# A change to a kernel

A Trainium2 kernel in Tile. Each change is traced through the code before it is run; then its result is given, and at the end why.

## The inputs

From the reference program:

~~~python
D_MODEL = 1024
BATCH = 1
SEQ = 512
DEPTH = 2
GRID_W = 64
CTX_LEN = 256
Q_BLOCK = 128
ROPE_BASE = 10000.0
LN_EPS = 1e-5
RMS_EPS = 1e-6
MLA_HEADS = 8
MLA_Q_RANK = 256
MLA_KV_RANK = 128
MLA_NOPE_DIM = 64
MLA_ROPE_DIM = 32
MLA_V_DIM = 64
MLA_SCALE = (MLA_NOPE_DIM + MLA_ROPE_DIM) ** -0.5
HG_HEADS = 4
HG_KEY_DIM = 128
HG_VAL_DIM = 128
HG_CHUNK = 64
HG_SCALE = HG_KEY_DIM ** -0.5
DIFF_HEADS = 4
DIFF_HEAD_DIM = 64
DIFF_V_DIM = 2 * DIFF_HEAD_DIM
DIFF_SCALE = DIFF_HEAD_DIM ** -0.5
BRANCH_WIDTH = 512
N_BRANCHES = 3
FF_HIDDEN = -(-8 * D_MODEL // (3 * 256)) * 256
DEEPNORM_ALPHA = (2 * DEPTH) ** 0.25
DEEPNORM_BETA = (8 * DEPTH) ** -0.25
IN_SPLITS = (
    MLA_Q_RANK, MLA_KV_RANK, MLA_ROPE_DIM,
    HG_HEADS * HG_KEY_DIM, HG_HEADS * HG_KEY_DIM,
    HG_HEADS * HG_KEY_DIM, HG_HEADS * HG_VAL_DIM,
    HG_HEADS * HG_VAL_DIM,
    DIFF_HEADS * 2 * DIFF_HEAD_DIM, DIFF_HEADS * 2 * DIFF_HEAD_DIM, DIFF_HEADS * DIFF_V_DIM,
)
~~~

The reference program's inputs, by name, type and shape:

~~~text
x: float32 [1, 512, 1024]
c: float32 [1, 1024]
ctx: float32 [1, 256, 1024]
c_ctx: float32 [1024]
w_mod: float32 [2, 1024, 6144]
b_mod: float32 [2, 6144]
w_in: float32 [2, 1024, 4512]
mla_q_norm: float32 [2, 256]
mla_kv_norm: float32 [2, 128]
w_uq: float32 [2, 256, 768]
w_ukv: float32 [2, 128, 1024]
hg_lb_logits: float32 [2, 2, 512]
hg_norm: float32 [2, 128]
diff_lambda: float32 [2, 4, 64]
diff_subln: float32 [2, 128]
w_branch: float32 [2, 3, 512, 1024]
w_gate: float32 [2, 3, 1024, 1024]
b_gate: float32 [2, 3, 1024]
w_o: float32 [2, 1024, 1024]
ln1_g: float32 [2, 1024]
ln1_b: float32 [2, 1024]
w_ff1: float32 [2, 1024, 5632]
w_ff2: float32 [2, 2816, 1024]
ln2_g: float32 [2, 1024]
ln2_b: float32 [2, 1024]
~~~

## The kernel

This version passes the check below. Parts that the changes do not touch are left out, as marked.

~~~python
import math
from contextlib import ExitStack
import numpy as np
import concourse.bass as bass
import concourse.tile as tile
from concourse import mybir
from concourse._compat import with_exitstack
F32 = mybir.dt.float32
F32R = mybir.dt.float32r
U8 = mybir.dt.uint8
AF = mybir.ActivationFunctionType
ALU = mybir.AluOpType
AX = mybir.AxisListType
P = 128
D = 1024
NK = 8
TX, TC, T = 512, 256, 768
XO = TC
DEPTH = 2
FF = 2816
NFF = FF // P
LN_EPS, RMS_EPS = 1e-5, 1e-6
ALPHA = (2 * DEPTH) ** 0.25
MLA_SCALE = 96 ** -0.5
DIFF_SCALE = 64 ** -0.5
HG_SCALE = 128 ** -0.5
NLEV = 7
O_HQ, O_FF, O_FB, O_HI, O_HG, O_DQ, O_DK, O_DV = 416, 928, 1440, 1952, 2464, 2976, 3488, 4000
GX, GC = (XO, TX), (0, TC)
XT = [2, 3, 4, 5]
CT = [0, 1]
def mmcost(n):
    return max(n, 250) * 0.000422
def rope_tables(rot):
    rows, gw = TX // 64, 64
    row, col = np.meshgrid(np.arange(rows, dtype=np.float32), np.arange(gw, dtype=np.float32), indexing="ij")
    nf = rot // 4
    inv = (np.float32(10000.0) ** (-np.arange(nf, dtype=np.float32) / np.float32(nf))).astype(np.float32)
    ang = np.concatenate([row.reshape(-1, 1) * inv, col.reshape(-1, 1) * inv], axis=-1).astype(np.float32)
    return np.cos(ang).astype(np.float32), np.sin(ang).astype(np.float32)
def const_arrays():
# ... lines 42 to 47 left out
        same = (i[:, None] // (2 * b)) == (i[None, :] // (2 * b))
# ... lines 49 to 65 left out
    out["k_rope_m"] = (rm * np.float32(MLA_SCALE)).astype(np.float32)
    rk = np.zeros((P, 4, 2, 32), np.float32)
    c4, s4 = c.reshape(4, P, 16), s.reshape(4, P, 16)
    for t in range(4):
        rk[:, t, 0, :16] = c4[t]
        rk[:, t, 0, 16:] = c4[t]
        rk[:, t, 1, :16] = -s4[t]
        rk[:, t, 1, 16:] = s4[t]
    out["k_rope_k"] = rk.reshape(P, 4 * 64)
    sel = np.zeros((5, 2), np.float32)
    for j in range(2):
# ... lines 77 to 84 left out
    def __init__(self, clock, eng):
        self.clock, self.eng = clock, eng
    def __getattr__(self, op):
        def call(*a, **k):
            self.clock.note(self.eng, op, a, k)
            return getattr(getattr(self.clock.nc, self.eng), op)(*a, **k)
        return call
class Clock:
    def __init__(self, nc):
        self.nc = nc
        self.at = dict(tensor=0.0, vector=0.0, scalar=0.0, gpsimd=0.0, sync=0.0, dma=0.0)
        self.wrote, self.used, self.prev, self.rings = {}, {}, {}, {}
        for e in ("tensor", "vector", "scalar", "gpsimd", "sync"):
            setattr(self, e, Port(self, e))
    def ring(self, key, bufs, tile):
        r = self.rings.setdefault(key, [])
        name = tile.tensor.name
        r.append(name)
        if len(r) > bufs:
            self.prev[name] = r[-bufs - 1]
        return tile
    @staticmethod
# ... lines 107 to 119 left out
    def over(self, log, ap, eng=None):
        t = 0.0
        ws = log.get(ap.tensor.name)
        if ws:
            for a, b in self.spans(ap):
                for x, y, e, g in ws:
                    if e > t and x <= b and a <= y and g != eng:
                        t = e
        return t
    def ready(self, *aps):
        return max(self.over(self.wrote, ap) for ap in aps)
    def freed(self, *aps):
        return max(self.over(self.used, ap) for ap in aps)
    def whole(self, name):
        return max([w[2] for w in self.used.get(name, ())], default=0.0)
    def next(self, key, bufs):
        r = self.rings.get(key, ())
        return self.whole(r[-bufs]) if len(r) >= bufs else 0.0
    def mark(self, log, ap, end, eng):
        ws = log.setdefault(ap.tensor.name, [])
        for a, b in self.spans(ap):
            ws[:] = [w for w in ws if not (a <= w[0] and w[1] <= b and w[2] <= end)]
            ws.append((a, b, end, eng))
    def note(self, eng, op, a, k):
# ... lines 144 to 158 left out
        else:
            if eng == "tensor":
                slow = op == "transpose" or n < 250 or ins[0].dtype == F32
                c, lat = max(n * (0.00084 if slow else 0.000422), 0.03) * (2 if ins[0].dtype == F32 and op != "transpose" and n < 250 else 1), 0.2
            elif eng == "vector":
                c, lat = 0.065 + n * (0.00052 if op == "tensor_copy" else 0.00065 if op == "tensor_scalar" else 0.00105), 0.15
            elif eng == "scalar":
                c, lat = 0.09 + n * 0.00083 + (0.1 if len(outs) > 1 else 0.0), 0.15
            else:
# ... lines 168 to 175 left out
class At:
    def __init__(self, t):
        self.t = t
class Need:
    def __init__(self, tok):
        self.tok = tok
class Job:
    def __init__(self, body, load=None, n=0, eng="vector", cost=0.0):
        self.body, self.load, self.n, self.eng, self.cost = body, load, n, eng, cost
        self.raw = self.hi = self.lo = None
        self.defer = self.late = False
        self.conv = None
class Kern:
    def __init__(self, ctx, tc, I, out):
        self.ctx, self.tc, self.I, self.out = ctx, tc, I, out
# ... lines 191 to 194 left out
        self.cp = ec(tc.tile_pool(name="const", bufs=1))
        self.wp = ec(tc.tile_pool(name="wp", bufs=2, reuse_waits="tile"))
        self.hp = ec(tc.tile_pool(name="hp", bufs=2, reuse_waits="tile"))
        self.sp = ec(tc.tile_pool(name="sp", bufs=22, reuse_waits="tile"))
        self.smp = ec(tc.tile_pool(name="smp", bufs=16, reuse_waits="tile"))
        self.pp = ec(tc.tile_pool(name="pp", bufs=2, space=bass.MemoryType.PSUM, reuse_waits="tile"))
        self.dp = ec(tc.tile_pool(name="dp", bufs=1, space=bass.MemoryType.DRAM))
        self.kp = self.fp = None
        self.kctx = self.fctx = None
        self.jobs, self.side, self.every, self.tick = [], [], 0, 0
        self.jpos = 0
        self.cur = None
        self.wjobs = []
        self.wload = self.wconv = 0
        self.rawout = [0, 0]
        self.loflip = 0
        self.modpost = None
        self.modq = []
        self.b1q = []
    def nm(self, s):
        self.cnt += 1
        return f"{s}{self.cnt}"
    def slab(self, dt=F32):
        return self.sp.tile([P, T], dt, tag="s", name=self.nm("s"))
    def k6(self, shape, dt=F32):
        return self.ck.ring("k", 8, self.kp.tile(shape, dt, tag="k", name=self.nm("k")))
    def sm(self, n):
        return self.smp.tile([P, n], F32, tag=f"sm{n}", bufs=12 if n <= 2 else 3, name=self.nm("sm"))
    def bank(self):
        return self.ck.ring("b", 4, self.pp.tile([P, 512], F32, tag="b", bufs=4, name=self.nm("b")))
    def sbank(self):
        return self.ck.ring("S", 2, self.pp.tile([P, 1024], F32, tag="S", bufs=2, name=self.nm("S")))
    def dram(self, shape):
        return self.dp.tile(shape, F32, name=self.nm("d"))
    def ln4(self):
        return self.fp.tile([P, D], F32, tag="ln", bufs=6, name=self.nm("ln"))
    def openF(self):
        self.fctx = ExitStack()
        self.fp = self.fctx.enter_context(self.tc.tile_pool(name=self.nm("F"), bufs=4, reuse_waits="tile"))
    def closeF(self):
        self.fctx.close()
        self.fp = None
    def openM(self):
        self.kctx = ExitStack()
        self.kp = self.kctx.enter_context(self.tc.tile_pool(name=self.nm("M"), bufs=8, reuse_waits="tile"))
    def closeM(self):
        self.kctx.close()
        self.kp = None
    def add(self, job):
        if self.side and job.load is not None and self.every:
            self.tick += 1
            while self.tick >= self.every and self.side:
                self.tick -= self.every
                j = self.side.pop(0)
                self._add(j)
                while self.side and self.side[0].load is None:
                    self._add(self.side.pop(0))
        self._add(job)
    def _add(self, job):
        self.jobs.append(job)
        if job.load is not None:
            job.widx = len(self.wjobs)
            self.wjobs.append(job)
    def flush_side(self):
        while self.side:
            self._add(self.side.pop(0))
    def pump(self):
        while self.wload < len(self.wjobs):
            j = self.wjobs[self.wload]
            if self.rawout[0] < 2:
                pool, j.rk, tag, bufs = self.wp, 0, "wr", 2
            elif j.late and self.fp is not None and self.rawout[1] < 1:
                pool, j.rk, tag, bufs = self.fp, 1, "wrf", 1
            else:
                return
            self.rawout[j.rk] += 1
            j.raw = self.ck.ring(tag, bufs, pool.tile([P, D], F32, tag=tag, bufs=bufs, name=self.nm("wr")))
            j.load(j.raw)
            self.wload += 1
    def split_w(self, hi, lo, raw, eng=None):
        nc = self.nc
        nc.scalar.copy(hi, raw)
        (eng or nc.vector).tensor_tensor(lo, raw, hi.bitcast(F32), ALU.subtract)
    def do_conv(self, upto):
        self.pump()
        while self.wconv < min(upto, len(self.wjobs)):
            j = self.wjobs[self.wconv]
            if j.conv is not None:
                j.conv(j)
                self.rawout[j.rk] -= 1
                self.wconv += 1
                self.pump()
                continue
            j.hi = self.ck.ring("wh", 3, self.wp.tile([P, D], F32R, tag="wh", bufs=3, name=self.nm("wh")))
            j.lo = self.ck.ring("wl", 3, self.wp.tile([P, D], F32R, tag="wl", bufs=3, name=self.nm("wl")))
            self.split_w(j.hi[:, :j.n], j.lo[:, :j.n], j.raw[:, :j.n], getattr(self.nc, j.eng))
            self.rawout[j.rk] -= 1
            self.wconv += 1
            self.pump()
    def dstep(self):
        if self.cur is None:
            if self.jpos >= len(self.jobs):
                return None
            job = self.jobs[self.jpos]
            self.jpos += 1
            if job.load is not None:
                self.do_conv(job.widx + 2)
            self.cur = (job, job.body(job), [0], [None], self.jpos - 1)
            self.spent = 0.0
        job, gen, n, need, _ = self.cur
        if need[0] is not None:
            if need[0] not in self.done:
                return None
            need[0] = None
        n[0] += 1
        if job.load is not None and n[0] == 2 and not job.defer:
            self.do_conv(job.widx + 3)
        try:
            r = next(gen)
        except StopIteration:
            self.cur = None
            return 0.0
        if isinstance(r, Need):
            if r.tok not in self.done:
                need[0] = r.tok
# ... lines 320 to 323 left out
    def until(self, tok):
        while tok not in self.done:
            c = self.dstep()
            assert c is not None, (tok, self.cur and self.cur[3])
    def weave(self, lgen):
        owed = 0.0
        for r in lgen:
            if isinstance(r, Need):
                self.until(r.tok)
                owed = min(owed, 0.0)
                continue
            if isinstance(r, At):
                while self.ck.at["tensor"] < r.t - 0.1 and self.dstep() is not None:
                    pass
                continue
            owed += r
            while owed > 0.3:
                c = self.dstep()
                if c is None:
                    owed = 0.0
                    break
                owed -= c
    def drain(self):
        while self.jpos < len(self.jobs) or self.cur is not None:
            c = self.dstep()
            assert c is not None, self.cur[3]
    def split(self, hi, lo, src, lo_eng=None):
        nc = self.nc
        nc.scalar.copy(hi, src)
        (lo_eng or nc.vector).tensor_tensor(lo, src, hi.bitcast(F32), ALU.subtract)
    def mm3(self, out, lh, ll, rh, rl, first, last):
        nc = self.nc
        nc.tensor.matmul(out, lh, rh, start=first, stop=False)
        nc.tensor.matmul(out, lh, rl, start=False, stop=False)
        nc.tensor.matmul(out, ll, rh, start=False, stop=last)
    def fm_body(self, nk, rhs, groups, evac, m=P, wofs=0, needs=None):
        def body(job):
            hi = job.hi[:].rearrange("p (k n) -> p k n", k=NK)
            lo = job.lo[:].rearrange("p (k n) -> p k n", k=NK)
            yield from self.fm_groups(lambda k: (hi[:, wofs + k, :m], lo[:, wofs + k, :m]), nk, rhs, groups, evac, m, needs)
        return body
# ... lines 365 to 377 left out
    def hrhs(self, h):
        hi, lo = h
        return lambda k, o, n: (hi[:, k, o:o + n], lo[:, k, o:o + n])
    def load_fm(self, w, kt):
        def load(raw):
            n = w.shape[1]
            self.nc.sync.dma_start(
                raw[:].rearrange("p (k n) -> p k n", k=NK)[:, :kt, :n], w.rearrange("(k p) n -> p k n", p=P))
        return load
    def setup(self):
        nc, I, cp = self.nc, self.I, self.cp
        self.ident = cp.tile([P, P], F32, name="ident")
        nc.sync.dma_start(self.ident[:], I["k_ident"])
        self.vec = cp.tile([P, 8], F32, name="vec")
        nc.sync.dma_start(self.vec[:], I["k_vec"])
        self.sel = cp.tile([5, 2], F32, name="sel")
        nc.sync.dma_start(self.sel[:], I["k_sel"])
        self.ab = {}
        self.mhalf = cp.tile([P, 8], F32, name="mhalf")
        nc.vector.memset(self.mhalf[:], -0.5)
        self.colv, self.mc, self.bmT = [], [], []
        for l in range(DEPTH):
# ... lines 400 to 414 left out
            bm = cp.tile([P, 48], F32, name=f"bmT{l}")
            nc.vector.tensor_copy(bm[:], ps[:, 128:176])
            self.bmT.append(bm)
            cv = cp.tile([P, 96], F32, name=f"colv{l}")
            nc.vector.tensor_copy(cv[:, :93], ps[:, :93])
            self.colv.append(cv)
            self.mc.append(cp.tile([P, 4, NK, 2], F32, name=f"mc{l}"))
# ... lines 422 to 424 left out
        ca = self.cact = cp.tile([P, 16], F32, name="cact")
        nc.vector.tensor_mul(ca[:], cv[:, 45:61], sg[:])
        self.c4 = cp.tile([P, NK, 4], F32R, name="c4")
# ... lines 428 to 434 left out
        self.e2 = cp.tile([P, 2, 2], F32R, name="e2")
        nc.scalar.copy(self.e2[:].rearrange("p a b -> p (a b)"), e2[:])
        self.grow = [self.dram([2, 2, D]) for _ in range(DEPTH)]
    def setup_late(self):
        nc, I, cp = self.nc, self.I, self.cp
        self.mask = cp.tile([P, NLEV, P], U8, name="mask")
# ... lines 441 to 445 left out
        self.rd = cp.tile([P, 2, TX], F32, name="rd")
        nc.sync.dma_start(self.rd[:].rearrange("p a b -> p (a b)"), I["k_rope_d"])
        self.rm = cp.tile([P, TX], F32, name="rm")
        nc.sync.dma_start(self.rm[:], I["k_rope_m"])
        self.rk = cp.tile([P, 4, 2, 32], F32, name="rk")
# ... lines 451 to 454 left out
        def t8(s):
            return cp.tile([P, 2, 4], F32, name=s)
# ... lines 457 to 471 left out
        for l in range(DEPTH):
            li = 0.8 - 0.6 * math.exp(-0.3 * l)
            dl = self.slab()
            nc.gpsimd.dma_start(dl[:, :256], I["diff_lambda"][l:l + 1].rearrange("o a b -> o (a b)").to_broadcast([P, 256]))
            dv = dl[:, :256].rearrange("p (a b c) -> p a b c", a=2, b=2)
            pr = dl[:, 256:384].rearrange("p (a c) -> p a c", a=2)
# ... lines 478 to 481 left out
            nl = cp.tile([P, 1], F32, name=f"nlam{l}")
# ... lines 483 to 485 left out
            sg = cp.tile([P, 1], F32, name=f"subg{l}")
            nc.vector.tensor_scalar(sg[:], self.colv[l][:, 4:5], 1.0 - li, None, ALU.mult)
            self.subg.append(sg)
    def mod_block(self, l, blk):
        nc, I = self.nc, self.I
        st = {}
        sec, half = blk // 2, blk % 2
        def post(mr):
            p2 = self.bank()
            if sec in (2, 5):
                nc.tensor.matmul(p2[:2, :], self.sel[:], mr[:5, :512], start=True, stop=True)
                gs = self.slab()
                nc.scalar.copy(gs[:2, :512], p2[:2, :])
                nc.sync.dma_start(self.grow[l][:, 0 if sec == 2 else 1, half * 512:(half + 1) * 512], gs[:2, :512])
            else:
                for q in range(4):
# ... lines 502 to 505 left out
                t4 = tv[:].rearrange("p (q e) -> p q e", q=4)
                si = {0: 0, 1: 1, 3: 2, 4: 3}[sec]
                dst = self.mc[l][:, si, half * 4:half * 4 + 4, :]
                nc.vector.tensor_tensor(dst, t4[:, :, 0:2], t4[:, :, 2:4], ALU.add)
                nc.vector.tensor_tensor(dst, dst, t4[:, :, 4:5].to_broadcast([P, 4, 2]), ALU.add)
                if si in (1, 3):
                    nc.vector.tensor_scalar(dst, dst, 1.0, None, ALU.add)
            self.done.add(f"mod{l}_{blk}")
        def mk(u):
            w = I["w_mod"][l][u * 256:(u + 1) * 256, blk * 512:(blk + 1) * 512]
            def load(raw):
                nc.sync.dma_start(raw[:].rearrange("p (k n) -> p k n", k=2), w.rearrange("(k p) n -> p k n", p=P))
            def body(job):
                if u == 0:
                    st["ps"] = self.bank()
                    st["mr"] = self.slab()
                    nc.sync.dma_start(st["mr"][4:5, :512], I["b_mod"][l:l + 1, blk * 512:(blk + 1) * 512])
                ps, mr = st["ps"], st["mr"]
                for k2 in range(2):
# ... lines 525 to 527 left out
                yield 0.87
                if u == 0 and self.modpost is not None:
                    self.modpost()
                    self.modpost = None
                    yield 0.8
                if u == 3:
                    nc.scalar.copy(mr[:4, :512], ps[:4, :])
                    self.modpost = lambda: post(mr)
            return Job(body, load, 1024, cost=0.87)
        return [mk(u) for u in range(4)]
    def mod_block_v(self, l, blk):
        nc, I = self.nc, self.I
        st = {}
        sec, half = blk // 2, blk % 2
        def fin():
            hi, lo = (self.fp.tile([P, D], F32R, tag="ln", bufs=6, name=self.nm("ln")) for _ in range(2))
            acc = st["acc"]
            self.split(hi[:], lo[:], acc[:])
            st["hl"] = hi, lo
        def post():
            hi, lo = st["hl"]
            ps = self.bank()
            for j, (v, w) in enumerate(((0, hi), (1, hi), (0, lo), (1, lo))):
                nc.tensor.matmul(ps[:2, :], self.e2[:, v, :], w[:, v * 512:(v + 1) * 512], start=(j == 0), stop=(j == 3))
            gs = self.fp.tile([P, D], F32, tag="ln", bufs=6, name=self.nm("ln"))
            if sec in (2, 5):
                nc.sync.dma_start(gs[:2, 512:], I["b_mod"][l:l + 1, blk * 512:(blk + 1) * 512].to_broadcast([2, 512]))
                nc.vector.tensor_tensor(gs[:2, :512], ps[:2, :], gs[:2, 512:], ALU.add)
                nc.sync.dma_start(self.grow[l][:, 0 if sec == 2 else 1, half * 512:(half + 1) * 512], gs[:2, :512])
                self.done.add(f"mod{l}_{blk}")
            else:
                nc.scalar.copy(gs[:2, :512], ps[:2, :])
                st["gs"] = gs
        def post2():
            gs = st["gs"]
            p2 = self.bank()
            for q in range(4):
                nc.tensor.transpose(p2[:, q * 2:q * 2 + 2], gs[:2, q * P:(q + 1) * P], self.ident[:2, :2])
            si = {0: 0, 1: 1, 3: 2, 4: 3}[sec]
            dst = self.mc[l][:, si, half * 4:half * 4 + 4, :]
            nc.vector.tensor_tensor(dst, p2[:, :8].rearrange("p (q e) -> p q e", q=4),
                                    self.bmT[l][:, blk * 4:blk * 4 + 4].unsqueeze(2).to_broadcast([P, 4, 2]), ALU.add)
            if si in (1, 3):
                nc.vector.tensor_scalar(dst, dst, 1.0, None, ALU.add)
            self.done.add(f"mod{l}_{blk}")
        def mk(u):
            w = I["w_mod"][l][u * 256:(u + 1) * 256, blk * 512:(blk + 1) * 512]
            def load(raw):
                nc.sync.dma_start(raw[:].rearrange("p (k n) -> p k n", k=2), w.rearrange("(k p) n -> p k n", p=P))
            def conv(job):
                if u == 0:
                    st["acc"] = self.ln4()
# ... lines 580 to 591 left out
            def body(job):
                yield 0.0
                if self.modq:
                    self.modq.pop(0)()
                if u == 3:
                    self.modq += [fin, post] + ([post2] if sec not in (2, 5) else [])
            j = Job(body, load, 1024)
            j.conv = conv
            return j
        return [mk(u) for u in range(4)]
    def mod_flush(self):
        def body(job):
            while self.modq:
                yield 3.0
                self.modq.pop(0)()
            if self.modpost is not None:
                self.modpost()
                self.modpost = None
            yield 0.8
        return [Job(body)]
    def affine(self, key, l, which, ln):
        nc = self.nc
        sh, sc = self.mc[l][:, 2 * which], self.mc[l][:, 2 * which + 1]
        if ln is None:
            self.ab[key] = (sc, sh)
            return
        g = self.colv[ln[0]][:, ln[1]:ln[1] + 8].unsqueeze(2).to_broadcast([P, NK, 2])
        b = self.colv[ln[0]][:, ln[1] + 8:ln[1] + 16].unsqueeze(2).to_broadcast([P, NK, 2])
        A, B = (self.cp.tile([P, NK, 2], F32, name=self.nm("ab")) for _ in range(2))
        nc.vector.tensor_tensor(A[:], sc, g, ALU.mult)
        nc.vector.tensor_tensor(B[:], sc, b, ALU.mult)
        nc.vector.tensor_tensor(B[:], B[:], sh, ALU.add)
        self.ab[key] = (A[:], B[:])
    def mod_tile(self, key, t, xo, h):
        nc = self.nc
        cx = 0 if t in XT else 1
        A, B = self.ab[key]
# ... lines 629 to 648 left out
    def new_h(self):
        return [self.hp.tile([P, NK, T], F32R, tag="h", name=self.nm("h")) for _ in range(2)]
    def b1_weights(self, l):
        nc = self.nc
        self.b1w = []
        for u in range(4):
            raw = self.ln4()
            rv = raw[:, :832].rearrange("p (k n) -> p k n", k=2)
            nc.sync.dma_start(rv, self.I["w_in"][l][u * 256:(u + 1) * 256, 0:416].rearrange("(k p) n -> p k n", p=P))
            for k in range(2):
                hi, lo = self.slab(F32R), self.slab(F32R)
                self.split_w(hi[:, :416], lo[:, :416], rv[:, k, :])
                self.b1w.append((hi, lo))
# ... lines 662 to 716 left out
    def b1_finish(self, l):
        yield 3.0
        self.b1_post()
        o = 0 if l == 0 else XO
        self.cqT = []
        for j in range(3):
            hi, lo = self.slab(F32R), self.slab(F32R)
            oo = o if j < 2 else 0
            self.split(hi[:, oo:], lo[:, oo:], self.cr[j][:, oo:])
            self.cqT.append((hi, lo))
        self.done.add(f"cq{l}")
        yield 1.0
    def uq_jobs(self, l):
        nc, I = self.nc, self.I
# ... lines 731 to 735 left out
            def load(raw, w=w):
                rv = raw[:].rearrange("p (k h n) -> p k h n", k=2, h=4)
                for k in range(2):
                    ww = w[k * P:(k + 1) * P].rearrange("p (h n) -> p h n", h=4)
                    nc.sync.dma_start(rv[:, k, :, 0:96], ww)
                    nc.sync.dma_start(rv[:, k, :, 96:112], ww[:, :, 80:96])
                    nc.sync.dma_start(rv[:, k, :, 112:128], ww[:, :, 64:80])
# ... lines 743 to 749 left out
                    def evac(ps, o, n):
                        if o == XO:
                            nc.scalar.activation(qs[0:64, o:o + n], ps[0:64, :n], AF.Identity, scale=MLA_SCALE)
                            nc.vector.tensor_tensor(qs[64:96, o:o + n], ps[64:96, :n], self.rm[64:96], ALU.mult)
                            tmp = self.slab()
                            nc.vector.tensor_tensor(tmp[64:96, :n], ps[96:128, :n], self.rm[96:128], ALU.mult)
                            nc.gpsimd.tensor_tensor(qs[64:96, o:o + n], qs[64:96, o:o + n], tmp[64:96, :n], ALU.add)
                        else:
                            nc.scalar.activation(qs[0:96, o:o + n], ps[0:96, :n], AF.Identity, scale=MLA_SCALE)
# ... lines 759 to 764 left out
        def load(raw):
            w = I["w_ukv"][l].rearrange("p (h a n) -> p a h n", h=8, a=2)
            rv = raw[:].rearrange("p (a h n) -> p a h n", a=2, h=8)
            for a in range(2):
                nc.sync.dma_start(rv[:, a], w[:, a])
# ... lines 770 to 774 left out
                def evac(ps, o, n):
                    if o == XO:
                        nc.scalar.copy(ks[:, o:o + n], ps[:, :n])
                    else:
                        nc.vector.tensor_copy(ks[:, o:o + n], ps[:, :n])
# ... lines 780 to 809 left out
            def body(job, nmj=nmj, j=j, groups=groups, park=park, ctxn=ctxn):
                s = self.slab()
                def evac(ps, o, n):
                    if o == XO:
                        nc.scalar.copy(s[:, o:o + n], ps[:, :n])
                    else:
                        nc.vector.tensor_copy(s[:, o:o + n], ps[:, :n])
                yield from self.fm_body(NK, self.hrhs(self.h), groups, evac, needs=[f"hx{l}", f"hc{l}"])(job)
                o = 0 if ctxn else XO
                nc.sync.dma_start(park[:, o:], s[:, o:])
                self.done.add(f"win{l}_{nmj}{j}")
            self.add(Job(body, self.load_fm(w, NK), 1024, "gpsimd", 24 * sum(mmcost(g[1]) for g in groups)))
    def mla(self, l):
# ... lines 823 to 827 left out
        tiles = []
# ... lines 829 to 832 left out
        st = {}
        self.ypark = {}
        yslab = {}
        SS = [self.sbank() for _ in range(2)]
        def prep_load(h):
            raw, rk = self.slab(), self.slab()
            o = 0 if l == 0 else XO
            nc.sync.dma_start(raw[:96, o:], self.qpark[h][:, o:])
            nc.sync.dma_start(rk[0:64], self.kpark[h // 2][(h % 2) * 64:(h % 2) * 64 + 64])
            st["raw", h] = raw, rk
        def prep(h):
            raw, rk = st.pop(("raw", h))
            o = 0 if l == 0 else XO
            q = self.k6([P, 2, T], F32R)
            self.split(q[:96, 0, o:], q[:96, 1, o:], raw[:96, o:])
            self.split(kt[h % 2][0:64, 0], kt[h % 2][0:64, 1], rk[0:64])
            st["q", h] = q
        def sA(i):
            h, t, nkc = tiles[i]
            q, k = st["q", h], kt[h % 2]
            S = SS[i % 2]
            ts = slice(t * P, (t + 1) * P)
            nkeys = nkc * P
            for a, b in ((0, min(512, nkeys)),) + (((512, nkeys),) if nkeys > 512 else ()):
                self.mm3(S[:, a:b], q[:96, 0, ts], q[:96, 1, ts], k[:96, 0, a:b], k[:96, 1, a:b], True, True)
        def sB(i):
            h, t, nkc = tiles[i]
            S = SS[i % 2]
            n = nkc * P
            mx, sm, pr = self.sm(1), self.sm(1), self.slab()
            nc.vector.reduce_max(mx[:], S[:, :n], AX.X, negate=True)
            nc.scalar.activation(pr[:, :n], S[:, :n], AF.Exp, bias=mx[:], accum_out=sm[:])
            st["E", i] = pr, sm
        def sB2(i):
            h, t, nkc = tiles[i]
            n = nkc * P
            pr, sm = st.pop(("E", i))
            rs = self.sm(1)
            nc.vector.reciprocal(rs[:], sm[:])
            nc.gpsimd.tensor_scalar(pr[:, :n], pr[:, :n], rs[:], 1.0, ALU.mult, ALU.mult)
            st["P", i] = pr
# ... lines 874 to 948 left out
    def diff(self, l):
        nc, ck = self.nc, self.ck
        o0 = 0 if l == 0 else XO
        tiles = []
# ... lines 953 to 956 left out
        st = {}
        def prep_load(h):
            r = [self.slab() for _ in range(5)]
            for rr, rs, nmj, o in ((r[0], r[1], "dq", o0), (r[2], r[3], "dk", 0)):
                w = self.win[nmj, h]
                nc.sync.dma_start(rr[:, o:], w[:, o:])
                for a in range(0, P, 32):
                    nc.sync.dma_start(rs[a:a + 32, XO:], w[a ^ 32:(a ^ 32) + 32, XO:])
            nc.sync.dma_start(r[4][:], self.win["dv", h][:])
            st["raw", h] = r
# ... lines 967 to 996 left out
        def sA(i, mp):
            h, t, nkc = tiles[i]
            qab, kab, ql = st["qk", h]
            S = SS[mp]
            ts = slice(t * P, (t + 1) * P)
            nkeys = nkc * P
            r = slice(64 * mp, 64 * mp + 64)
            for a, b in ((0, min(512, nkeys)),) + (((512, nkeys),) if nkeys > 512 else ()):
                nc.tensor.matmul(S[:, a:b], qab[:, mp, ts], kab[:, mp, a:b], start=True, stop=False)
                nc.tensor.matmul(S[:, a:b], ql[r, ts], kab[r, mp, a:b], start=False, stop=True)
        def sB(i, mp):
            h, t, nkc = tiles[i]
            S = SS[mp]
            n = nkc * P
            mx, sm, pr = self.sm(1), self.sm(1), self.slab()
            nc.vector.reduce_max(mx[:], S[:, :n], AX.X, negate=True)
            nc.scalar.activation(pr[:, :n], S[:, :n], AF.Exp, bias=mx[:], accum_out=sm[:])
            st["E", i, mp] = pr, sm
        def sB3(i):
            h, t, nkc = tiles[i]
            n = nkc * P
            p1, s1 = st.pop(("E", i, 0))
            p2, s2 = st.pop(("E", i, 1))
            rho, r1 = self.sm(1), self.sm(1)
            nc.vector.reciprocal(rho[:], s2[:])
            nc.vector.scalar_tensor_tensor(rho[:], rho[:], self.nlam[l][:], s1[:], ALU.mult, ALU.mult)
            nc.vector.scalar_tensor_tensor(p1[:, :n], p2[:, :n], rho[:], p1[:, :n], ALU.mult, ALU.add)
            nc.vector.reciprocal(r1[:], s1[:])
            st["PD", i] = p1
            st["r1", i] = r1
# ... lines 1027 to 1077 left out
        SS = [self.sbank() for _ in range(2)]
# ... lines 1079 to 1121 left out
    def vw(self, t, off, dims):
        a = t[:]
        return bass.AP(tensor=a.tensor, offset=a.offset + off, ap=[a.ap[0]] + dims)
    def hgrn(self, l):
# ... lines 1126 to 1128 left out
        st = {}
        def loads(h):
            r = {}
            for nmj in ("ff", "fb", "hq", "hi", "hg"):
                r[nmj] = self.slab()
                o = 0 if nmj in ("ff", "fb", "hi") else o0
                nc.sync.dma_start(r[nmj][:, o:], self.win[nmj, h][:, o:])
            st["raw", h] = r
        def gen(h):
            r = st.pop(("raw", h))
            KK, QQ, TT = self.k6([P, 2, T]), self.k6([P, 2, T]), self.k6([P, 2, T])
# ... lines 1140 to 1165 left out
            G = self.sbank()
# ... lines 1167 to 1176 left out
            def kcopy(lv):
                b = 1 << lv
                nbx = (T - o0) // (2 * b)
                kc = self.slab()
                nc.scalar.copy(kc[:, o0:].rearrange("p (a u i) -> p a u i", u=2, i=b),
                               self.vw(KK, o0, [[2 * b, nbx], [T + b, 2], [1, b]]))
                return kc
            kc = kcopy(0)
            for lv in range(NLEV):
# ... lines 1186 to 1190 left out
                G = self.sbank()
# ... lines 1192 to 1261 left out
            O = self.sbank()
# ... lines 1263 to 1299 left out
    def merge_jobs(self, l, br, seq):
        nc, I = self.nc, self.I
        o0 = 0 if l == 0 else XO
        groups = [GX, GC] if l == 0 else [GX]
        st = {}
        gates, brans = [], []
        def yprep():
            st["y"] = []
            for j in range(4):
                raw = self.slab()
                nc.sync.dma_start(raw[:, o0:], self.ypark[br, j][:, o0:])
                yk = self.k6([P, 2, T], F32R)
                self.split(yk[:, 0, o0:], yk[:, 1, o0:], raw[:, o0:])
                st["y"].append(yk)
        def ytry():
            if "y" not in st and f"y{l}_{br}" in self.done and f"y{l}_2" in self.done:
                yprep()
        for o in range(8):
            def gate(job, o=o):
                sg = self.slab()
                st["sg", o] = sg
                ytry()
                def evac(ps, oo, n):
                    nc.scalar.activation(sg[:, oo:oo + n], ps[:, :n], AF.Sigmoid, bias=self.colv[l][:, 5 + br * 8 + o:6 + br * 8 + o])
                yield from self.fm_body(NK, self.hrhs(self.h), groups, evac)(job)
            jg = Job(gate, self.load_fm(I["w_gate"][l, br][:, o * P:(o + 1) * P], NK), 1024, "gpsimd", 24 * sum(mmcost(g[1]) for g in groups))
            gates.append(jg)
            def bran(job, o=o):
                sg = st.pop(("sg", o))
                if "y" not in st:
                    yield Need(f"y{l}_{br}")
                    yield Need(f"y{l}_2")
                    yprep()
                if seq > 0:
                    mo = self.slab()
                    nc.sync.dma_start(mo[:, o0:], self.mpark[o][:, o0:])
                def evac(ps, oo, n):
                    nc.vector.tensor_tensor(sg[:, oo:oo + n], sg[:, oo:oo + n], ps[:, :n], ALU.mult)
                    if seq > 0:
                        nc.gpsimd.tensor_tensor(sg[:, oo:oo + n], sg[:, oo:oo + n], mo[:, oo:oo + n], ALU.add)
# ... lines 1340 to 1349 left out
                if o == 7:
                    st.clear()
                    self.done.add(f"m{l}_{seq}")
            brans.append(Job(bran, self.load_fm(I["w_branch"][l, br][:, o * P:(o + 1) * P], 4), 512, "gpsimd", 12 * sum(mmcost(g[1]) for g in groups)))
        lag = 8 if seq == 2 else 1
        for o in range(8 + lag):
# ... lines 1356 to 1359 left out
    def sweep_jobs(self, key, w, nk, tiles, lhs, use_s, needs=()):
# ... lines 1361 to 1363 left out
        for k in range(nk):
            def load(raw, k=k):
                nc.sync.dma_start(raw[:], w[k * P:(k + 1) * P, :])
            def body(job, k=k):
                if k == 0:
                    for tok in needs:
                        yield Need(tok)
                    for ti, t in enumerate(tiles):
                        if use_s[ti]:
# ... lines 1373 to 1381 left out
                        ws = slice(hf * 512, hf * 512 + 512)
                        nc.tensor.matmul(acc[t][hf], lhi(ts), job.hi[:, ws], start=(k == 0), stop=False)
                        nc.tensor.matmul(acc[t][hf], lhi(ts), job.lo[:, ws], start=False, stop=False)
                    for hf in range(2):
                        ws = slice(hf * 512, hf * 512 + 512)
                        nc.tensor.matmul(acc[t][hf], llo(ts), job.hi[:, ws], start=False, stop=(k == nk - 1))
                    yield 1.3
                if k == nk - 1:
                    self.done.add(key)
            jb = Job(body, load, 1024, "vector")
            jb.late = k >= 3
            self.add(jb)
    def bcast(self, src):
        t = self.fp.tile([P, D], F32, tag="bc", bufs=3, name=self.nm("bc"))
        self.nc.sync.dma_start(t[:], src.to_broadcast([P, D]))
        return t
    def ln_evac(self, key, t, gb):
        x1 = self.ln4()
        a = self.acc[key].pop(t)
        for hf in range(2):
            hs = slice(hf * 512, hf * 512 + 512)
            self.nc.vector.tensor_tensor(x1[:, hs], gb[:, hs], a[hf], ALU.mult)
        return x1
    def ln_res(self, res):
        r = self.ln4()
        self.nc.sync.dma_start(r[:], res)
        return r
# ... lines 1409 to 1422 left out
    def ln_affine(self, x1, lng, lnb, out, eng):
        eng.tensor_tensor(x1[:], x1[:], lng[:], ALU.mult)
        eng.tensor_tensor(x1[:], x1[:], lnb[:], ALU.add)
        self.nc.sync.dma_start(out, x1[:])
    def ln_tiles(self, tl, xs, lng, lnb, rs, out, key, h, f):
        for i in range(len(tl) + 1):
            if i < len(tl):
                yield from self.ln_tile(xs[i], rs(tl[i]), f)
                yield f
                if key is None:
                    self.ln_affine(xs[i], lng, lnb, out(tl[i]), self.nc.vector)
            if i >= 1 and key is not None:
                yield from self.mod_tile(key, tl[i - 1], xs[i - 1], h)
                if out is not None:
                    self.ln_affine(xs[i - 1], lng, lnb, out(tl[i - 1]), self.nc.gpsimd)
    def ff1_jobs(self, l):
        nc, I = self.nc, self.I
        full = l == 0
        groups = [GX, GC] if full else [GX]
        needs = [f"h2x{l}", f"h2c{l}"][:len(groups)]
        self.act = [None] * NFF
        every, self.every = self.every, 0
        for j in range(NFF):
            if j == 1:
                self.every, self.tick = every, 0.0
            st = {}
            def gate(job, j=j, st=st):
                def evac(ps, o, n):
                    st["g", o] = self.fp.tile([P, TX], F32, tag="ac", bufs=4, name=self.nm("ac"))
                    nc.scalar.activation(st["g", o][:, :n], ps[:, :n], AF.Silu)
                first = full and j == 0
                fm = self.fm_body(NK, self.hrhs2, groups[:1] if first else groups, evac, needs=needs)
                if first:
                    st["late"] = self.fm_body(NK, self.hrhs2, groups[1:], evac, needs=needs[1:])(job)
                yield from fm(job)
            def up(job, j=j, st=st):
                a = self.slab()
                self.act[j] = a
                def evac(ps, o, n):
                    nc.vector.tensor_tensor(a[:, o:o + n], st["g", o][:, :n], ps[:, :n], ALU.mult)
                if "late" in st:
                    job.defer = True
                    yield from self.fm_body(NK, self.hrhs2, groups[:1], evac)(job)
                    yield from st["late"]
                    yield from self.fm_body(NK, self.hrhs2, groups[1:], evac)(job)
                else:
                    yield from self.fm_body(NK, self.hrhs2, groups, evac)(job)
                if j == NFF - 1:
                    self.done.add(f"act{l}")
            w = I["w_ff1"][l]
            self.add(Job(gate, self.load_fm(w[:, j * P:(j + 1) * P], NK), 1024))
            self.add(Job(up, self.load_fm(w[:, FF + j * P:FF + (j + 1) * P], NK), 1024))
    def hrhs2(self, k, o, n):
        return self.h2[0][:, k, o:o + n], self.h2[1][:, k, o:o + n]
    def act_split(self, k, o, n):
        key = (o, n)
        def get(kk):
            d = self.actp.setdefault(key, {})
            if kk < NFF and kk not in d:
                hi = self.fp.tile([P, TX], F32R, tag="ac", bufs=4, name=self.nm("ac"))
                lo = self.fp.tile([P, TX], F32R, tag="ac", bufs=4, name=self.nm("ac"))
                self.split(hi[:, :n], lo[:, :n], self.act[kk][:, o:o + n], self.nc.vector)
                d[kk] = (hi, lo)
            return d.get(kk)
# ... lines 1487 to 1491 left out
def build(ctx, tc, I, out):
    nc = tc.nc
    K = Kern(ctx, tc, I, out)
    K.acc, K.actp, K.mpark, K.m = {}, {}, {}, {}
# ... lines 1496 to 1499 left out
    def entry(l):
        K.b1_weights(l)
        K.cr = [K.slab() for _ in range(4)]
    def start0():
# ... lines 1504 to 1508 left out
        for i, t in enumerate(order + [None]):
            if t is not None:
                if t not in xin:
                    xin[t] = K.ln4()
# ... lines 1513 to 1519 left out
        K.b1w = None
# ... lines 1521 to 1523 left out
    with tc.manual_schedule():
        K.openF()
        K.setup()
        for blk in (2, 0, 3, 1):
            for j in K.mod_block(0, blk):
                K.add(j)
        K.add(K.mod_flush()[0])
        K.h = K.new_h()
        K.win = {}
# ... lines 1533 to 1537 left out
        for l in range(DEPTH):
            full = l == 0
            K.closeF()
            K.openM()
# ... lines 1542 to 1544 left out
            if l == 0:
                K.side, K.every = sum([K.mod_block(0, b) for b in range(4, 12)], []) + K.mod_flush(), 1
            K.win_jobs(l, nhg)
            e1 = len(K.jobs)
# ... lines 1549 to 1552 left out
            K.flush_side()
            sets = [("wa", XT[:2])] + ([("wb", XT[2:]), ("wc", CT)] if full else [("wb", XT[2:3]), ("wc", XT[3:])])
            ml = lambda k: ((lambda ts: K.m[k][0][:, ts]), (lambda ts: K.m[k][1][:, ts]))
            prev = None
# ... lines 1557 to 1560 left out
            def lm(l=l):
                yield from K.mla(l)
                yield from K.diff(l)
                yield from K.hgrn(l)
            K.weave(lm())
            K.until(f"m{l}_2")
            K.closeM()
            K.openF()
            h2 = K.new_h()
            K.h2 = h2
            x1d = {t: K.dram([P, D]) for t in order}
            x2d = {t: K.dram([P, D]) for t in order}
            if full:
                K.side, K.every = sum([K.mod_block_v(1, b) for b in range(12)], []) + K.mod_flush(), 0.85
            K.ff1_jobs(l)
            K.flush_side()
            fx, fc = f"fx{l}", f"fc{l}"
            if full:
                K.sweep_jobs(fx, I["w_ff2"][l], NFF, XT, lambda k: K.act_split(k, XO, TX), [1, 1, 0, 0], [f"h2c{l}"])
            else:
                K.sweep_jobs(fx, I["w_ff2"][l], NFF, XT[:2], lambda k: K.act_split(k, XO, 256), [1, 1], [f"h2c{l}"])
                K.sweep_jobs(fc, I["w_ff2"][l], NFF, XT[2:], lambda k: K.act_split(k, XO + 256, 256), [0, 0])
            if full:
                K.sweep_jobs(fc, I["w_ff2"][l], NFF, CT, lambda k: K.act_split(k, 0, TC), [1, 1], [f"ev_{fx}"])
                K.win1 = {}
                K.win = K.win1
# ... lines 1587 to 1589 left out
            def ln1(l=l):
                for b in range(6, 10):
                    yield Need(f"mod{l}_{b}")
                K.affine(f"mid{l}", l, 1, (l, 61))
                gx = K.bcast(K.grow[l][0:1, 0])
                lng, lnb = K.bcast(I["ln1_g"][l:l + 1]), K.bcast(I["ln1_b"][l:l + 1])
                for nm_, tl in sets:
                    key = f"{nm_}{l}"
                    if full and nm_ == "wc":
                        gx = K.bcast(K.grow[l][1:2, 0])
                    rs = {t: K.ln_res(res[t]) for t in tl}
                    yield Need(key)
                    xs = [K.ln_evac(key, t, gx) for t in tl]
                    K.done.add("ev_" + key)
                    yield 1.0
                    yield from K.ln_tiles(tl, xs, lng, lnb, rs.pop, lambda t: x1d[t][:], f"mid{l}", h2, 1.4)
                    if tl[-1] == XT[-1]:
                        K.done.add(f"h2x{l}")
                K.done.add(f"h2c{l}")
            def ln2(l=l):
                if full:
                    for b in range(4):
                        yield Need(f"mod1_{b}")
                    K.affine("in1", 1, 0, (0, 77))
                gx = K.bcast(K.grow[l][0:1, 1])
                lng, lnb = K.bcast(I["ln2_g"][l:l + 1]), K.bcast(I["ln2_b"][l:l + 1])
                if full:
                    rs = {t: K.ln_res(x1d[t][:]) for t in XT[:2]}
                    yield Need(fx)
                    xs = [K.ln_evac(fx, t, gx) for t in XT]
                    K.done.add("ev_" + fx)
                    yield 1.0
                    K.h = hn = K.new_h()
                    yield from K.ln_tiles(XT, xs, lng, lnb, lambda t: rs.pop(t, None) or K.ln_res(x1d[t][:]), lambda t: x2d[t][:], "in1", hn, 1.6)
                    gc = K.bcast(K.grow[l][1:2, 1])
                    K.done.add("hx1")
                    rc = [K.ln_res(x1d[t][:]) for t in CT]
                    yield Need(fc)
                    xs = [K.ln_evac(fc, t, gc) for t in CT]
                    K.done.add("ev_" + fc)
# ... lines 1630 to 1643 left out
                else:
                    for key, tl in ((fx, XT[:2]), (fc, XT[2:])):
                        rs = {t: K.ln_res(x1d[t][:]) for t in tl}
                        yield Need(key)
                        xs = [K.ln_evac(key, t, gx) for t in tl]
                        K.done.add("ev_" + key)
# ... lines 1650 to 1658 left out
def tile_hybrid_backbone(ctx, tc, out, ins):
    build(ctx, tc, ins, out)
_INS = ["x", "c", "ctx", "c_ctx", "w_mod", "b_mod", "w_in", "mla_q_norm", "mla_kv_norm", "w_uq", "w_ukv", "hg_lb_logits",
        "hg_norm", "diff_lambda", "diff_subln", "w_branch", "w_gate", "b_gate", "w_o", "ln1_g", "ln1_b", "w_ff1", "w_ff2",
        "ln2_g", "ln2_b"]
def kernel(**inputs):
# ... lines 1665 to 1670 left out
    for name, a in src.items():
        arrays[f"in_{name}_dram"] = a
        aps[name] = nc.dram_tensor(f"in_{name}_dram", a.shape, mybir.dt.from_np(a.dtype), kind="ExternalInput").ap()
    out = nc.dram_tensor("out_0_dram", (1, TX, D), F32, kind="ExternalOutput").ap()
# ... lines 1675 to 1679 left out
~~~

## The check

Each version is built for the chip and then run in the instruction-level simulator with its race detector on. The run must end, and the outputs must be finite and agree with the reference within bounds. A version can fail by a data race, a semaphore race, a deadlock, NaN or inf, wrong values, a read of memory that it has not written, or a refusal by the build. The simulator fills memory that was never written with NaN and refuses most reads of bytes that still belong to an earlier tile. Tile gives a tile its slot at its first write; tiles of one tag take their slots in the order in which the code first writes them, while other ready work may be reordered; a deadlock over slots is found when the kernel is built.

## Change 1, to the kernel above

~~~diff
--- before.py
+++ after.py
@@ -25,6 +25,7 @@
 DIFF_SCALE = 64 ** -0.5
 HG_SCALE = 128 ** -0.5
 NLEV = 7
+MODJ = 3
 O_HQ, O_FF, O_FB, O_HI, O_HG, O_DQ, O_DK, O_DV = 416, 928, 1440, 1952, 2464, 2976, 3488, 4000
 GX, GC = (XO, TX), (0, TC)
 XT = [2, 3, 4, 5]
@@ -206,7 +207,7 @@
         self.cur = None
         self.wjobs = []
         self.wload = self.wconv = 0
-        self.rawout = [0, 0]
+        self.rawout = [0, 0, 0]
         self.loflip = 0
         self.modpost = None
         self.modq = []
@@ -261,7 +262,11 @@
     def pump(self):
         while self.wload < len(self.wjobs):
             j = self.wjobs[self.wload]
-            if self.rawout[0] < 2:
+            if j.conv is not None:
+                if self.rawout[2] == 2:
+                    return
+                pool, j.rk, tag, bufs = self.fp, 2, "ln", 6
+            elif self.rawout[0] < 2:
                 pool, j.rk, tag, bufs = self.wp, 0, "wr", 2
             elif j.late and self.fp is not None and self.rawout[1] < 1:
                 pool, j.rk, tag, bufs = self.fp, 1, "wrf", 1
@@ -540,6 +545,9 @@
         st = {}
         sec, half = blk // 2, blk % 2
         def fin():
+            if sec in (2, 5):
+                st["gs"] = gs = self.bc()
+                nc.sync.dma_start(gs[:2, 512:], I["b_mod"][l:l + 1, blk * 512:(blk + 1) * 512].to_broadcast([2, 512]))
             hi, lo = (self.fp.tile([P, D], F32R, tag="ln", bufs=6, name=self.nm("ln")) for _ in range(2))
             acc = st["acc"]
             self.split(hi[:], lo[:], acc[:])
@@ -549,15 +557,14 @@
             ps = self.bank()
             for j, (v, w) in enumerate(((0, hi), (1, hi), (0, lo), (1, lo))):
                 nc.tensor.matmul(ps[:2, :], self.e2[:, v, :], w[:, v * 512:(v + 1) * 512], start=(j == 0), stop=(j == 3))
-            gs = self.fp.tile([P, D], F32, tag="ln", bufs=6, name=self.nm("ln"))
             if sec in (2, 5):
-                nc.sync.dma_start(gs[:2, 512:], I["b_mod"][l:l + 1, blk * 512:(blk + 1) * 512].to_broadcast([2, 512]))
+                gs = st["gs"]
                 nc.vector.tensor_tensor(gs[:2, :512], ps[:2, :], gs[:2, 512:], ALU.add)
                 nc.sync.dma_start(self.grow[l][:, 0 if sec == 2 else 1, half * 512:(half + 1) * 512], gs[:2, :512])
                 self.done.add(f"mod{l}_{blk}")
             else:
+                st["gs"] = gs = self.bc()
                 nc.scalar.copy(gs[:2, :512], ps[:2, :])
-                st["gs"] = gs
         def post2():
             gs = st["gs"]
             p2 = self.bank()
@@ -1391,8 +1398,10 @@
             jb = Job(body, load, 1024, "vector")
             jb.late = k >= 3
             self.add(jb)
+    def bc(self):
+        return self.fp.tile([P, D], F32, tag="bc", bufs=3, name=self.nm("bc"))
     def bcast(self, src):
-        t = self.fp.tile([P, D], F32, tag="bc", bufs=3, name=self.nm("bc"))
+        t = self.bc()
         self.nc.sync.dma_start(t[:], src.to_broadcast([P, D]))
         return t
     def ln_evac(self, key, t, gb):
@@ -1443,7 +1452,7 @@
         self.act = [None] * NFF
         every, self.every = self.every, 0
         for j in range(NFF):
-            if j == 1:
+            if j == MODJ:
                 self.every, self.tick = every, 0.0
             st = {}
             def gate(job, j=j, st=st):
@@ -1611,6 +1620,7 @@
                     for b in range(4):
                         yield Need(f"mod1_{b}")
                     K.affine("in1", 1, 0, (0, 77))
+                yield Need(f"act{l}")
                 gx = K.bcast(K.grow[l][0:1, 1])
                 lng, lnb = K.bcast(I["ln2_g"][l:l + 1]), K.bcast(I["ln2_b"][l:l + 1])
                 if full:
~~~

### Trace

1. Hunks in order.
- `MODJ = 3`: new constant.
- `self.rawout = [0, 0, 0]`: a third raw counter.
- `pump`: a job with `conv` takes its raw from `self.fp`, tag `ln`, bufs 6, at most 2 out. It used tag `wr` before.
- `fin`: for sec 2 and 5 it takes a tag `bc` tile (bufs 3) and loads `b_mod` into rows 0:2, columns 512:1024.
- `post`: the tag `ln` tile `gs` is gone. Sec 2/5 uses the one from `fin`; other sections take a `bc` tile here.
- `bc()`/`bcast`: a helper with the same tag, shape and bufs.
- `ff1_jobs`: side jobs start at j == 3 instead of j == 1.
- `ln2`: `yield Need(f"act{l}")` before its first three `bcast` calls.

2. Raw counter. `pump` adds 1 to `rawout[j.rk]` and `do_conv` subtracts at the same `rk` in both branches. Index 2 exists. The bound is `if self.rawout[2] == 2: return`; the counter moves by one, so it cannot pass 2. This closes.

3. Is the ordinary raw path still bounded? Non-conv jobs meet `elif self.rawout[0] < 2`, then `late`, then return, as before. Only `mod_block_v` sets `j.conv`, and those jobs exist only while layer 0's `fp` is open (after `K.openF()`), so `self.fp` is not None. Layer 0's `mod_block` jobs have `conv` None and keep `wr`. Closed.

4. Bytes read from `gs`. In `fin`, `gs[:2, 512:]` is written by DMA. In `post`, the vector add reads `gs[:2, 512:]` and `ps[:2, :]`, writes `gs[:2, :512]`, and the store reads that. For other sections `post` writes `gs[:2, :512]` and `post2` transposes only those columns. Every read has a writer under the same name. VectorE takes one PSUM input, which is legal. Closed.

5. Start of the side jobs. The weight queue begins g0, u0, g1, u1, g2, u2 (indices 0 to 5). At j = 3, `add` sees tick 1 >= 0.85 and puts side job s0 at index 6 before g3. s0's raw is allocated once u2's raw is loaded, which follows u1's conversion. The first `up` sets `job.defer = True`, so u0 makes no early `do_conv(widx + 3)`; g1's start calls `do_conv(4)`, which converts index 3. By then u0 has run `st["late"]`, which carries the need `h2c0`, so `ln1` has emitted all its `ln` tiles. No overlap with `ln1` here.

6. Steady `ln` use, for a middle block b: acc of b, acc of b+1 (conversion runs ahead of the bodies), two raws, `hi` and `lo`. That is 6 of 6, and `post` frees `hi` and `lo`. With nothing else using `ln` it fits. The question is whether anything else uses `ln` or `bc` before the side jobs end.

7. How many side jobs get in before the end of `ff1`? There are 12 blocks of 4, so 48, plus the flush job. `NFF` = 22. Adds with `every` = 0.85 come from j = 3 to 21: 19 × 2 = 38. Then 38 / 0.85 = 44.7, so 44 jobs are popped (44 × 0.85 = 37.4 fits, 45 × 0.85 = 38.25 does not). With j == 1 there were 42 adds, 42 / 0.85 = 49.4, so all 48 and the flush job fitted. Now blocks 0 to 10 are in; after 37 adds 43 are popped, so the 44th (block 10, u = 3) lands just before `up` of j = 21. Block 11's four jobs and the flush are appended by `K.flush_side()` after `up` 21, and before the `fx` sweep.

8. Order around the token `act0`. `up` of j = 21 does `self.done.add(f"act{l}")`. Before it, block 10's u = 3 body did `self.modq += [fin, post]` (block 10: sec 5, no `post2`). Each body pops at most one entry, so block 10's `fin` runs in block 11's u = 0 body and its `post` in u = 1. Both come after `act0`. Blocks 0 to 3 are long done, so `ln2` passes `mod1_0..3`, and `Need("act0")` is met by `until` as soon as that step returns.

9. What `ln2` then emits. It takes `gx`, `lng`, `lnb`: three `bc` tiles, filling all 3 slots. Then `rs` takes two `ln` tiles, and `yield Need(fx)` drives the jobs. `gx` is next read in `xs = [K.ln_evac(fx, t, gx) for t in XT]`, after `fx`; `lng` and `lnb` are read in `ln_tiles`, later still. The lines that drive `ln2` are left out; it yields `Need`s like `ln1`, which `weave` meets through `until`.

10. Driving to `fx`: block 11's u = 0 body pops block 10's `fin`. It calls `self.bc()`, a fourth `bc` tile, and its first write is `nc.sync.dma_start(gs[:2, 512:], ...)`. That needs a slot of `gx`, `lng` or `lnb`, none released before `ln_evac` on `fx`. So the DMA waits for the `fx` sweep.

11. Does the `fx` sweep wait for that DMA? On the sync queue, `sweep_jobs` loads are issued with `nc.sync.dma_start` too, most of them behind the waiting one. Could a reordering of ready work free it? `post` of block 10 takes `self.bank()` (tag `b`, 4 slots), and its reader `nc.vector.tensor_tensor(gs[:2, :512], ps[:2, :], gs[:2, 512:], ALU.add)` needs `gs`. The `fx` sweep covers four token tiles of two halves with `use_s` [1, 1, 0, 0]. The allocation lines are left out, but two tiles with no `S` bank point to four `b` banks, which follow `post`'s bank in tag order. Then the sweep needs that bank released, the release needs `gs`, `gs` needs `gx` free, and `gx` needs the sweep. The cycle would hold beyond mere queue order.

12. `ln` tag at the same point. Live are acc of block 10, acc of block 11, up to two raws of block 11, and the two `rs` tiles that wait for `ln_tiles` after `fx`: 6 of 6, with block 10's `fin` still wanting `hi` and `lo`. A raw frees only by a later conversion. This is tight as well, and points the same way.

13. Could the flush avoid it? `mod_flush` only pops further: block 11's `fin` asks for yet another `bc` tile before the sweep. It adds a second waiter of the same kind.

14. Weighing. The data paths close. The certain fault is slots: delaying the side jobs to j = 3 leaves block 11 after `act0`, while `Need("act0")` lets `ln2` hold all three `bc` slots until `fx`, and `fin` asks for a fourth ahead of `fx`. Neither can go first. The forecast is a deadlock over slots, found when the kernel is built.

Verdict before the run: it deadlocks (chance of passing: 5 in 100).

### Result

The version deadlocked.

~~~text
DeadlockException: Deadlock detected!
Tile bc2494_13909 (needed by I-13910, InstDMACopy from kernel.py::91) is waiting for a slot of tag 'bc' of pool 'F1922' (bufs=3); all of that tag's slots are held by bc2489_13893, bc2490_13895, bc2491_13897.
Tile ln2496_13912 (needed by I-13914, InstTensorTensor from kernel.py::91) is waiting for a slot of tag 'ln' of pool 'F1922' (bufs=6); all of that tag's slots are held by ln2449_13544, ln2481_13820, ln2492_13899, ln2493_13901, ln2495_13911, wr2485_13842.
If the tiles on a line above must be live at the same time, raise bufs= for their tag or give some of them another tag.
  line 1685, in kernel: with tile.TileContext(nc) as tc:
~~~

## Trying a fix

Steps 7 to 12 found it: bc2494 is block 10's `gs` from `fin`; bc2489, bc2490 and bc2491 are ln2's `gx`, `lng`, `lnb`. ln2496 is `fin`'s `lo`, behind two `rs` tiles. ln2 must also wait for block 11's `post`, whose token is mod1_11.

~~~diff
--- before.py
+++ after.py
@@ -1622,4 +1622,6 @@
                     K.affine("in1", 1, 0, (0, 77))
                 yield Need(f"act{l}")
+                if full:
+                    yield Need("mod1_11")
                 gx = K.bcast(K.grow[l][0:1, 1])
                 lng, lnb = K.bcast(I["ln2_g"][l:l + 1]), K.bcast(I["ln2_b"][l:l + 1])
~~~

`post` of block 11 adds mod1_11 before the `fx` sweep, so ln2 takes its `bc` and `rs` tiles only after the last `fin`. The wait is reachable, since block 11 and the flush job precede `fx`. Without ln2, `ln` peaks at two accumulators, two raws, `hi` and `lo`: six of six. The risk is an `ln` tile in the left-out lines of `conv`, or a second fault hidden so far; both look small. Chance of passing: 88 in 100.

The patched version passed the check.

The run confirms that, with `ln2` held until `mod1_11`, the build finds no slot deadlock and the results agree; the patched version was not run on a chip. The patch cures the fault for the check and keeps every line of the change, giving up the overlap of `ln2`'s first loads with block 11. The added wait is not the only possible repair: by count, 0.77 for 0.85 places all 48 jobs and the flush job before `act0`; that repair was not run.

## Why change 1 failed

A tile waits while all slots of its tag are held, as the message says; the build fails when the holders' release depends on work that cannot proceed before that tile. Here `gx` is released only after `yield Need(fx)`, behind block 11's jobs. How the sweep itself is held back is not named. Before the change the side jobs took no `bc` tile, and 42 adds at 0.85 placed all 48.

On a chip. The build stops while the instructions are being ordered, so no program exists and nothing reaches a chip.

The trace in hindsight. The forecast was right. Steps 7 to 10 decided it, and their counts hold when recomputed.

Step 12 is false in reaching "6 of 6" with two raws and in "still wanting `hi` and `lo`": the message lists one raw, `wr2485_13842`; `ln2495_13911`, likely `hi`, holds the sixth slot, and `ln2496_13912`, likely `lo`, waits.

Step 11 rests on left-out allocation lines and a guess; the message names no bank, so its "beyond mere queue order" is unproven. Step 9 notes that the lines driving `ln2` are left out; the held tiles fit its order. The failing result settles the doubt about `ln`: that tag too is exhausted. The patched version passes with the side jobs still starting at j = 3 and the rate still 0.85, so the late start alone is no fault once `ln2` waits for the last `post`.

To carry over. When a change moves tiles to a tag shared with another generator, or shifts the job that interleaves them, count by hand how many jobs land before the token that lets the other generator take all slots, and check that its holders can release them without later takers of that tag.
